# A change to a kernel

A Trainium2 kernel in raw Bass. Each change is traced through the code before it is run; then its result is given, and at the end why.

## The inputs

From the reference program:

~~~python
D_MODEL = 1024
BATCH = 1
SEQ = 512
DEPTH = 1
N_META = 16
HEAD_DIM = 64
SWA_Q_HEADS = D_MODEL // (2 * HEAD_DIM)
SWA_KV_HEADS = max(SWA_Q_HEADS // 4, 1)
SWA_GROUP = SWA_Q_HEADS // SWA_KV_HEADS
FOX_HEADS = D_MODEL // (2 * HEAD_DIM)
SWA_Q_W = SWA_Q_HEADS * HEAD_DIM
SWA_KV_W = SWA_KV_HEADS * HEAD_DIM
FOX_W = FOX_HEADS * HEAD_DIM
D_MIX = SWA_Q_W + FOX_W
OFF_QA = SWA_Q_W
OFF_KA = OFF_QA + SWA_KV_W
OFF_VA = OFF_KA + SWA_KV_W
OFF_QB = OFF_VA + FOX_W
OFF_KB = OFF_QB + FOX_W
OFF_VB = OFF_KB + FOX_W
D_PROJ = OFF_VB + FOX_HEADS
WINDOW = 128
BLOCK = 128
N_BUCKETS = 32
MAX_DISTANCE = 128
D_FF = -(-8 * D_MODEL // (3 * 256)) * 256
EPS = 1e-6
NEG_INF = -1e30
CHUNK = 64
A_HEADS = 8
A_DK = 128
A_DV = 128
A_QK = A_HEADS * A_DK
A_V = A_HEADS * A_DV
CONV_W = 4
CONV_CH = 2 * A_QK + A_V
B_HEADS = 8
B_DK = 128
B_DV = 128
B_K = B_HEADS * B_DK
B_V = B_HEADS * B_DV
IN_SPLITS = (A_QK, A_QK, A_V, A_HEADS, A_HEADS, A_V, B_K, B_V, B_K, B_V, D_MODEL, D_MODEL)
def setup_inputs(seed=0):
    out = dict(first_inputs(seed))
    for name, value in second_inputs(seed + 1).items():
        if name != "x":
            out[name + "_2"] = value
    return out
def setup_inputs(seed=0):
    import zlib
    import numpy as np
    out = dict(_drawn_inputs(seed))
    spreads = {}
    factors = {'sinks': 8.0,
     'norm1_2': 4.811,
     'a_onorm_2': 19.729,
     'b_lower_bound_2': 31.036,
     'b_onorm_2': 64.0,
     'norm2_2': 30.224,
     'final_norm_2': 8.08}
    for name, (base, spread) in spreads.items():
        noise = np.random.default_rng([zlib.crc32(name.encode()), seed]).standard_normal(out[name].shape)
        drawn = base * np.exp(spread * noise) if base else spread * noise
        out[name] = jnp.asarray(drawn.astype(out[name].dtype))
    for name, factor in factors.items():
        out[name] = (out[name] * factor).astype(out[name].dtype)
    return out
~~~

## The kernel

This version passes the check below. Parts that the changes do not touch are left out, as marked.

~~~python
from contextlib import ExitStack
import numpy as np
import concourse.bass as bass
from concourse import mybir
F32 = mybir.dt.float32
F32R = mybir.dt.float32r
I32 = mybir.dt.int32
U32 = mybir.dt.uint32
ALU = mybir.AluOpType
ACT = mybir.ActivationFunctionType
AX = mybir.AxisListType.X
P = 128
# ... lines 13 to 46 left out
PAIR = 2
# ... lines 48 to 50 left out
STREAM = [("in1", DENSE_IN + 3 * PAIR + MIXED_IN), ("out1", 8), ("gate_up", 2 * FT), ("down", DT * DOWN_CH),
          ("a_q", 8), ("a_k", 8), ("a_v", 8), ("a_gate", 8), ("branch_a", 8), ("g_a", 8),
          ("b_f", 8), ("b_q", 8), ("b_i", 8), ("b_gate", 8), ("branch_b", 8), ("g_b", 8),
          ("out2", 8), ("pq", 16)]
# ... lines 55 to 57 left out
for _name, _n in STREAM:
    TILE[_name] = _at
    _at += {"in1": DENSE_IN + 3 + MIXED_IN, "gate_up": 0, "down": DT, "b_i": 8 // PAIR}.get(_name, _n)
FIRST_OF = {}
_at = 0
for _name, _n in STREAM:
    FIRST_OF[_name] = _at
    _at += _n
CONV0, CONV1 = FIRST_OF["a_q"], FIRST_OF["a_gate"]
# ... lines 67 to 85 left out
def build(nc, xT, weights, params, beta_alpha_w, consts, toeplitz, sinks, keys, final_norm, experts, out):
    with ExitStack() as ctx:
        def sb(name, shape, dt=F32):
            return ctx.enter_context(nc.sbuf_tensor(name, shape, dt))
        def sem(name):
            return ctx.enter_context(nc.semaphore(name))
# ... lines 92 to 106 left out
        at_n = at_hi + PAIR * D
        at_arena = at_n + DT * L
        ring_r, w_hi, n_hi, *slots_r = second_names(
            ("ring_r", 0, RING * DT, P), ("w_hi", at_hi, PAIR * DT, P), ("n_hi", at_n, DT, L),
            *[(f"slot{n}_r", at_arena + n * DT * SEQ, DT, SEQ) for n in range(8)])
        ring_r = ring_r[:, :, :].rearrange("p (c k) m -> p c k m", k=DT)
        w_hi = w_hi[:, :, :].rearrange("p (c k) m -> p c k m", k=DT)
# ... lines 114 to 122 left out
        w_hi_f = sb("w_hi_f", [P, PAIR, DT, P])
# ... lines 124 to 137 left out
        level_mask = const("level").rearrange("p (l i) -> p l i", i=P)
        sel = const("sel").rearrange("p (h i) -> p h i", i=P)
        conv_w = param("conv").rearrange("p (t j) -> p t j", j=4)
        w_f = param("w_f").rearrange("p (k h) -> p k h", h=H)
        slot = DT * SEQ
        flat_h = h_all[:, :, :].rearrange("p k t -> p (k t)")
        def region(at, *shape):
            n = int(np.prod(shape))
            v = arena[:, at:at + n] if at < 8 * slot else flat_h[:, at - 8 * slot:at - 8 * slot + n]
            if len(shape) == 2:
                v = v.rearrange("p (a b) -> p a b", b=shape[1])
            if len(shape) == 3:
                v = v.rearrange("p (a b c) -> p a b c", b=shape[1], c=shape[2])
            return v
        B = [at * slot for at in range(9)]
        query_w = region(at_query_w, QUERY_W * DT, P).rearrange("p (c k) m -> p c k m", k=DT)
        at = 0
        q1 = region(at, 8, L); at += 8 * L
        k1 = region(at, 5, 2 * L).rearrange("p t (s c) -> p t s c", s=2); at += 10 * L
        v1 = region(at, 5, 640); at += 5 * 640
        at_mix = at
        mix1 = region(at, DT, L); at += DT * L
        bias_wr = region(at - DT * L, H, 2 * WIN)
        bias_mr = region(at - DT * L + H * 2 * WIN, 5, H, META)
        bias_w = region(at, H, 2 * WIN); at += H * 2 * WIN
        bias_m = region(at, 5, H, META); at += 5 * H * META
        f_row, f_abs, negcum, ones_row = (region(at + i * L, L) for i in range(4))
        toe_c, toe_r = region(at, TOE), region(at + 4 * L, TOE)
        prob = region(at, 3, 2 * (L + 2)).rearrange("p n (s c) -> p n s c", s=2); at += 6 * (L + 2)
        sink = region(at, H); at += H
        rstd = region(at, L)
        full1 = region(at + L, DT, L)
        neg = region(at, H, L); at += H * L
        logit = [region(at, 2, L + 2), region(8 * slot, 2, L + 2)]; at += 2 * (L + 2)
        assert at <= 8 * slot - DT * L
        at = 8 * slot + 2 * (L + 2)
        probT = region(at, 2, 5, 2 * P).rearrange("p n t (s q) -> p n t s q", s=2); at += 4 * 5 * P
        assert at <= 8 * slot + DT * L
        rstd2 = region(B[4] + slot // 2, SEQ)
        neg_own = gtmp[:, :, :].rearrange("p a b -> p (a b)")[:, 0:H * P].rearrange("p (h k) -> p h k", h=H)
        y1_squares = region(8 * slot - DT * L, DT, L)
        y1 = region(0, DT, L)
        ff = region(DT * L, FT, SEQ)
        squares2 = n_all[:, :, :].rearrange("p k t -> p (k t)")[:, 0:DT * SEQ].rearrange("p (k t) -> p k t", t=SEQ)
        rstd_ff = region(8 * slot - DT * L - SEQ, SEQ)
        assert DT * L + 2 * FT * SEQ <= 8 * slot - DT * L - SEQ
        def tokens(n):
            return region(B[n], DT, SEQ)
        def parts(n):
            return slots_r[n][:, :, :]
        def blocks(n):
            return region(B[n], TT, H, P)
        cx = region(B[8], 2, SEQ + 4)
        acc = region(B[8] + 2 * (SEQ + 4), 2, SEQ)
        rows, rowG = (region(B[8] + 4 * SEQ + 8 + i * SEQ, SEQ) for i in range(2))
        rowX, rowY = gtmp[:, 0, 0:SEQ], gtmp[:, 1, 0:SEQ]
        glast = sb("glast", [P, H, NC])
        state = sel
        vnew = sb("vnew", [P, H, P])
        rowT = vnew[:, 0:TT, :]
        rowE = vnew[:, TT:H, :].rearrange("p a b -> p (a b)")
        w_ba = vnew[:, :, :].rearrange("p a b -> p (a b)")[:, 0:DT * (32 + H)].rearrange("p (k h) -> p k h", h=32 + H)
        fin_g = vnew[:, :, :].rearrange("p a b -> p (a b)")
        lbound = sb("lbound", [P, 4, H])
        consts_in = sem("consts_in")
        ones_in = sem("ones_in")
        params_in = sem("params_in")
        x_in = [sem(f"x_in{i}") for i in range(2)]
        sq_first = sem("sq_first")
        keys_in = sem("keys_in")
        h_moved = sem("h_moved")
        toe_out = sem("toe_out")
        bias_in = sem("bias_in")
        chunk_in = [sem(f"chunk_in{i}") for i in range(RING)]
        query_w_in = sem("query_w_in")
        chunk_done = sem("chunk_done")
        hi_ready = sem("hi_ready")
        w_ready = sem("w_ready")
        w_low_dve = sem("w_low_dve")
        v_low_dve = sem("v_low_dve")
        query_low = sem("query_low")
        full_ready = sem("full_ready")
        gate_scaled = sem("gate_scaled")
        xhi_ready = sem("xhi_ready")
        low_moved = sem("low_moved")
        ff_upper = sem("ff_upper")
        ff_product = sem("ff_product")
        evac = sem("evac")
        value_bank = sem("value_bank")
        phase = sem("phase")
        pe_link = sem("pe_link")
        act_link = sem("act_link")
        dve_link = sem("dve_link")
        sq_ready = sem("sq_ready")
        sq_summed = sem("sq_summed")
        h_ready = sem("h_ready")
        sumsq_ready = sem("sumsq_ready")
        rstd_ready = sem("rstd_ready")
        norm_ready = sem("norm_ready")
        toe_ready = sem("toe_ready")
        f_ready = sem("f_ready")
        f_act = sem("f_act")
        f_dve = sem("f_dve")
        scores_ready = sem("scores_ready")
        scores_taken = sem("scores_taken")
        logits_ready = sem("logits_ready")
        exp_done = sem("exp_done")
        probs_ready = sem("probs_ready")
        probsT_ready = sem("probsT_ready")
        probsT_taken = sem("probsT_taken")
        mixed = sem("mixed")
        mixed_taken = sem("mixed_taken")
        keys_zeroed = sem("keys_zeroed")
        neg_ready = sem("neg_ready")
        neg_taken = sem("neg_taken")
        gated = sem("gated")
        ff_done = sem("ff_done")
        conv_in = sem("conv_in")
        conv_done = sem("conv_done")
        silu_done = sem("silu_done")
        s = {name: sem(name) for name in (
            "rows_out", "rows_in", "l2_sq", "l2_sum", "l2_rstd", "l2_done", "small_mm", "row_act", "row_dve", "rowT_ready",
            "rowT_taken", "bc_ready", "bc_taken", "glast_taken", "dec_set", "dec_exp", "kk_ready", "kk_taken", "kq_ready", "kq_taken",
            "tr_ready", "tr_taken", "inv_first", "inv_set", "inv_t", "inv_t_taken", "inv_x", "inv_x_taken", "inv_mask",
            "inv_turn", "inv_turn_taken",
            "uw_ready", "uw_taken", "ks_ready", "vnew_ready", "kv_ready", "os_ready", "o_taken", "state_ready",
            "lev_diff", "lev_exp", "lev_k", "lev_q", "lev_mm", "lev_taken", "lev_block", "hb_dve", "hb_act",
            "gain_set", "tok_sum", "sc_mm", "sc_taken", "idx_ready", "gate_in", "gate_exp", "tok_mm", "tok_out",
            "dots", "gelu", "coef", "gates_set", "diag", "v_used", "y_ready", "y_act", "y_out", "stored")}
        uv_in = [sem(f"uv_in{i}") for i in range(UV)]
        uv_first = [sem(f"uv_first{i}") for i in range(8)]
        OFF_RING = FIRST_OF["pq"] + RING
        def home(n):
            if OFF_RING <= n < OFF_RING + QUERY_W:
                c = n - OFF_RING
                return query_w[:, c], query_w_r[:, c], query_w_in, 16 * (c + 1)
            p = n if n < OFF_RING else n - QUERY_W
            return ring[:, p % RING], ring_r[:, p % RING], chunk_in[p % RING], 16 * (p // RING + 1)
        block = ctx.enter_context(nc.Block())
        def meet(eng, n):
            eng.drain().then_inc(phase, 1)
            eng.wait_ge(phase, 3 * n)
        ITEMS = [(tt, 0, pair) for pair in range(4) for tt in range(1, TT + 1)]
        ITEMS += [(tt, 1, pair) for tt in range(1, TT) for pair in range(2)]
        ITEMS += [(tt, 1, pair) for tt, pair in ((3, 2), (4, 0), (3, 3), (4, 1), (2, 2), (4, 2), (2, 3), (4, 3), (1, 2), (1, 3))]
        MIXED = [(0, 2), (0, 3), (1, 0), (1, 1), (1, 2), (1, 3)]
        MIXED_AT = [(n, j) for n in range(22) for j in range(2 if n < 16 or n % 3 == 0 else 3)]
        assert len(MIXED_AT) == MIXED_IN * DT
        MIXED_END = {MIXED_AT[DT * j + DT - 1]: j for j in range(MIXED_IN)}
        def mixed_before(kind, pair):
            return 1 + DENSE_IN + 3 + MIXED.index((kind, pair)) + 1 if (kind, pair) in MIXED else 0
        def item(n):
            tt, kind, pair = ITEMS[n]
            q0, qn = META + P * (tt - 1), P
            first = max(1, tt - 1) if kind == 0 else 1
            tiles = [(t, META + P * (t - 1)) for t in range(first, tt + 1)]
            keys = k1[:, 0] if kind == 0 else k1[:, 1 + pair]
            heads = slice(pair, pair + 5, 4) if kind == 0 else slice(2 * pair, 2 * pair + 2)
            return tt, kind, pair, q0, qn, tiles, P * len(tiles), q1[:, pair + 4 * kind, q0:q0 + qn], keys, heads
        FIRST = META + 3 * P
        QUERIES = (0, 1)
# ... lines 299 to 328 left out
        EARLY = 5
        CHUNK_AT = [(0, 1), (3, 4), (5, 6), (8, 10), (12, 13), (15, 17), (18, 20), (22, 24), (27, 29), (31, 33), (35, 37)]
        HALF_AT = {CHUNK_AT[h // 2][h % 2]: h for h in range(2 * (16 - EARLY))}
        LOWER_AT = {CHUNK_AT[c][1] + 2: EARLY + c + PAIR for c in range(16 - EARLY - PAIR)}
        LOWER_AT[0] = EARLY + 1
        BY_DVE = FIRST_OF["pq"] + EARLY - 1
# ... lines 335 to 338 left out
        TOP_AT = {}
        for _p, _first, _pairs in ((1, 0, 5), (2, 8, 5), (3, 22, 7), (4, 39, 7), (5, 47, 9), (6, 57, 7)):
            for _i in range(STEPS):
                _slot = _i * 2 * _pairs // STEPS
                TOP_AT.setdefault((_first + _slot // 2, _slot % 2), []).append((_p, _i))
        for n in range(PARTS, NPARTS - 2):
            for _after, _steps in ((2, (0, 1, 2)), (5, (3, 4, 5)), (8, (6, 7, 8)), (11, (9,)), (14, (10, 11))):
                TOP_AT[n * PART // 2 + _after, 1] = [(n + 3, _i) for _i in _steps]
        GATE_AT = {pair: _p for (pair, _), _steps in TOP_AT.items() for _p, _i in _steps if _i == 8}
        def piece(p):
            n = max(0, p - 1)
            heads = slice(p, p + 1) if p < 2 else slice(0, 2)
            bank = (6, 5)[p] if p < 2 else 6 + n % 2
            return n // PARTS, n % PARTS, heads, range(2 * heads.start, 2 * heads.stop), bank
        LAST_PAIR = TT * PAIRS // 2 - 1
        def buffer(e):
            n = e - SWITCH
            return (e % UV0, first_rows[e % UV0]) if e < SWITCH else (n % UV, rows_of[n % UV])
        def early_half(columns, m):
            return columns.rearrange("p (n w) -> p n w", w=2 * m)[:, :, 0:m]
        HALF = P // 2
        T_BANKS, X_BANKS, TURN_BANKS = (0, 1, 6), (2, 3, 7), (4, 5)
        KK_BANKS, KQ_BANKS = (4, 7), (5, 6)
        HALVES_AFTER = [0, 2, 2, 2] + [1] * 8 + [2, 0, 0, 0]
        CHUNK_AFTER = {}
        for u in range(len(HALVES_AFTER)):
            for n in range(sum(HALVES_AFTER[:u]), sum(HALVES_AFTER[:u + 1])):
                if n % 2:
                    CHUNK_AFTER[u] = n // 2
        VLOW0 = FIRST_OF["b_i"] + PAIR
        VLOW1 = VLOW0 + 8
        outb, squares = (w_hi_f[:, i, :, :].rearrange("p a b -> p (a b)") for i in range(2))
        hdot = sb("hdot", [P, UV])
        hgel = sb("hgel", [P, UV])
        coef = sb("coef", [P, UV])
        gsum = sb("gsum", [P, 2])
        rstd_tok = sb("rstd_tok", [P, TT])
        @block.sync
        def _(sp):
            sp.wait_ge(x_in[0], 16)
            for j in range(RING):
                sp.dma_start(ring[:, j], weights[j].rearrange("p (k m) -> p k m", m=P)).then_inc(chunk_in[j], 16)
            rounds = (OFF_RING - RING) // RING
            with sp.Fori(0, rounds) as i:
                for j in range(RING):
                    sp.wait_ge(chunk_done, i * RING + (j + 1))
                    sp.dma_start(ring[:, j], weights[bass.ds(i * RING + (RING + j), 1)].rearrange(
                        "o p (k m) -> (o p) k m", m=P)).then_inc(chunk_in[j], 16)
            sp.wait_ge(chunk_done, FIRST_OF["out2"] + 1)
            for n in range(OFF_RING, OFF_RING + QUERY_W):
                sp.dma_start(home(n)[0], weights[n].rearrange("p (k m) -> p k m", m=P)).then_inc(query_w_in, 16)
            for n in range(RING + rounds * RING, CHUNKS):
                if OFF_RING <= n < OFF_RING + QUERY_W:
                    continue
                before = n - RING if n < OFF_RING or n >= OFF_RING + QUERY_W + RING else n - RING - QUERY_W
                sp.wait_ge(chunk_done, before + 1)
                sp.dma_start(home(n)[0], weights[n].rearrange("p (k m) -> p k m", m=P)).then_inc(home(n)[2], 16)
            sp.wait_ge(s["v_used"], SWITCH)
            sp.dma_start(h_all[:, :, META:L], h_rest.ap()).then_inc(h_moved, 16)
            for t in range(TT - 1):
                sp.wait_ge(s["y_out"], t + 1)
                sp.dma_start(out[t * P:(t + 1) * P, :], outb).then_inc(s["stored"], 16)
            for half in range(2):
                cols = slice(half * 512, half * 512 + 512)
                sp.wait_ge(s["y_out"], TT + half)
                sp.dma_start(out[(TT - 1) * P:TT * P, cols], outb[:, cols]).then_inc(s["stored"], 16)
            sp.wait_ge(s["stored"], 16 * (TT + 1))
        @block.tensor
        def _(pe):
            mm, tr = nc.tensor.matmul, nc.tensor.transpose
            count = {"chunk": 0, "evac": 0, "sq": 0, "summed": 0, "norm": 0, "link": 0}
            def through(n):
                pe.drain().then_inc(phase, 1)
            def take():
                n = count["chunk"]
                count["chunk"] += 1
                if CONV0 <= n < CONV1:
                    pe.wait_ge(w_low_dve, n - CONV0 + 1)
                elif VLOW0 <= n < VLOW1:
                    pe.wait_ge(v_low_dve, n - VLOW0 + 1)
                elif n >= BY_DVE:
                    pe.wait_ge(query_low, n - BY_DVE + 1)
                else:
                    pe.wait_ge(w_ready, n + 1 - (CONV1 - CONV0) * (n >= CONV1) - (VLOW1 - VLOW0) * (n >= VLOW1))
                return w_hi[:, n % PAIR], home(n)[1]
            def banks(step=2):
                n = count["evac"]
                count["evac"] += 1
                if n >= 3:
                    pe.wait_ge(evac, n - 2)
                return step * (n % 3)
            def three(out, x, y, start, stop):
                mm(out, x[0], y[0], start=start, stop=False)
                mm(out, x[0], y[1], start=False, stop=False)
                return mm(out, x[1], y[0], start=False, stop=stop)
            def project(tiles, src, width, fresh=False, after=None, step=2, queries=()):
                for n in range(tiles):
                    w = take()
                    b = banks(step)
                    halves = 2 if width > 512 else 1
                    hw = width // halves
                    spans = [slice(META, L)] if n in queries else [slice(half * hw, half * hw + hw) for half in range(halves)]
                    for half, cs in enumerate(spans):
                        for k in range(DT):
                            if fresh and n == 0 and half == 0:
                                count["norm"] += 1
                                pe.wait_ge(norm_ready, count["norm"])
                            last = three(ps[:, b + half, 0:cs.stop - cs.start], [p[:, k, :] for p in w],
                                         [x[:, k, cs] for x in src], k == 0, k == DT - 1)
                    last.then_inc(chunk_done, 1)
                    if after:
                        after(n)
            def token_major(tiles, src, meta, after=None):
                for n in range(tiles):
                    at = count["evac"]
                    count["evac"] += 1
                    if not meta or n == 0:
                        pe.wait_ge(evac, at if n == 0 else at - 1)
                    b = 0 if meta else 4 * (n % 2)
                    for c in range(PAIR):
                        w = [p.rearrange("p (k a) b -> p k (a b)", a=PAIR) for p in take()]
                        groups = [(ps[:, b + t, 0:256], slice(META * meta + t * P, META * meta + (t + 1) * P)) for t in range(TT)]
                        if meta:
                            groups.append((ps[0:META, 6 + n % 2, 0:256], slice(0, META)))
                        for i, (out_, cs) in enumerate(groups):
                            if meta and n and c == 0:
                                pe.wait_ge(value_bank, TT * (n - 1) + min(i + 1, TT))
                                if i == TT and n >= 2:
                                    pe.wait_ge(evac, at - 1)
                            for k in range(DT // PAIR):
                                last = three(out_, [x[:, c * DT // PAIR + k, cs] for x in src], [p[:, k, :] for p in w],
                                             c == 0 and k == 0, c == PAIR - 1 and k == DT // PAIR - 1)
                        last.then_inc(chunk_done, 1)
                        if after:
                            after(PAIR * n + c)
                pe.wait_ge(evac, count["evac"])
            def sum_tile(src, k):
                count["sq"] += 1
                pe.wait_ge(sq_ready, count["sq"])
                width = src.shape[-1]
                halves = 2 if width > 512 else 1
                hw = width // halves
                for half in range(halves):
                    last = mm(ps[:, 6 + half, 0:hw], ones, src[:, k, half * hw:half * hw + hw],
                              start=(k == 0), stop=(k == DT - 1))
                if k == DT - 1:
                    last.then_inc(sumsq_ready, 1)
            def sum_squares(src):
                for k in range(DT):
                    sum_tile(src, k)
            def last_sums(src):
                count["sq"] += DT
                count["summed"] += 1
                pe.wait_ge(sq_summed, (DT - 2) * count["summed"])
                mm(ps[:, 6, :], ones, src[:, 0, :], start=True, stop=False)
                pe.wait_ge(sq_ready, count["sq"])
                mm(ps[:, 6, :], ones, src[:, DT - 1, :], start=False, stop=True).then_inc(sumsq_ready, 1)
            pe.wait_ge(ones_in, 16)
            for k in range(0, DT, 2):
                count["sq"] += 1
# ... lines 499 to 635 left out
            with pe.Fori(0, FT // 2 - 1) as i:
                for j in range(4):
                    w = w_hi[:, (c0 + j) % PAIR], ring_r[:, (c0 + j) % RING]
# ... lines 639 to 870 left out
            def values_half(i, part):
                if part == 0:
                    if i % PAIR == 0:
                        pe.wait_ge(evac, count["evac"])
                        count["evac"] += 1
                    taken_w["now"] = [p.rearrange("p (k a) b -> p k (a b)", a=PAIR) for p in take()]
                w = taken_w["now"]
                for t in (2 * part, 2 * part + 1):
                    for k in range(DT // PAIR):
                        last = three(ps[:, 6 + part, (t % 2) * 256:(t % 2) * 256 + 256],
                                     [x[:, i % PAIR * DT // PAIR + k, t * P:(t + 1) * P] for x in (hi2, parts(7))],
                                     [p[:, k, :] for p in w], i % PAIR == 0 and t % 2 == 0 and k == 0,
                                     i % PAIR == PAIR - 1 and t % 2 == 1 and k == DT // PAIR - 1)
                if part == 1:
                    last.then_inc(chunk_done, 1)
            for lv in range(len(LEVELS) + 1):
                for half in range(2):
# ... lines 888 to 891 left out
                    for t in range(TT):
# ... lines 893 to 895 left out
                        elif n >= LBANKS:
# ... lines 897 to 974 left out
            def by_tokens(t, bank):
                if t == 0:
                    pe.wait_ge(s["gain_set"], DT)
                if t >= 1:
                    pe.wait_ge(evac, TILE["pq"] + 16)
# ... lines 980 to 1012 left out
            pe.wait_ge(evac, TILE["pq"] + 2)
# ... lines 1014 to 1017 left out
            pe.wait_ge(evac, TILE["pq"] + 4)
            key_scores(1)
            pe.wait_ge(s["tok_out"], 2)
            for pair in range(PAIRS // 2):
# ... lines 1022 to 1026 left out
                if pair in SCORES_AT:
                    pe.wait_ge(evac, TILE["pq"] + min(16, 4 * SCORES_AT[pair]))
# ... lines 1029 to 1062 left out
        def _(act):
# ... lines 1064 to 1069 left out
            def upper(n):
                raw, low, landed, count_of = home(n)
                act.wait_ge(landed, count_of)
                if n >= PAIR:
                    act.wait_ge(chunk_done, n - PAIR + 1)
                fn(w_hi[:, n % PAIR], raw, ACT.Copy).then_inc(hi_ready, 1)
# ... lines 1076 to 1261 left out
            def upper_ahead(i, j):
                act.wait_ge(chunk_in[(c0 + j + 2) % RING], (i + ((c0 + j + 2) // RING + 1)) * 16)
                act.wait_ge(chunk_done, i * 4 + (c0 + j + 1))
                fn(w_hi[:, (c0 + j) % PAIR], ring[:, (c0 + j + 2) % RING], ACT.Copy).then_inc(hi_ready, 1)
# ... lines 1266 to 1436 left out
            def outputs(OT, done, roots, low):
                for c in range(NC):
# ... lines 1439 to 1443 left out
                    if c == NC - 1:
                        for k in range(DT):
                            low_part_back(low, k)
# ... lines 1447 to 1506 left out
            for u in range(2 * len(LEVELS) + 2):
# ... lines 1508 to 1518 left out
                if u in CHUNK_AFTER:
                    tile()
                    if CHUNK_AFTER[u] % PAIR == PAIR - 1:
                        n = CHUNK_AFTER[u] // PAIR
                        fn(VI[:, :, PAIR * n:PAIR * n + PAIR, :],
                           ps[:, 6:8, :].rearrange("p b (t h m) -> p (b t) h m", h=PAIR, m=P), ACT.Copy).then_inc(evac, 1)
# ... lines 1525 to 1564 left out
            def take_queries(n):
                fn(qpk[:, n, :], ps[:, 2 + (TILE["pq"] + n) % 3, :], ACT.Copy).then_inc(evac, 1)
# ... lines 1567 to 1628 left out
        def _(dve):
# ... lines 1630 to 1636 left out
            def lower(full, hi, lo):
                count["xhi"] += 1
                dve.wait_ge(xhi_ready, count["xhi"])
                return v.tensor_tensor(lo, full, hi.bitcast(F32), ALU.subtract)
# ... lines 1641 to 1687 left out
            link(v.scalar_tensor_tensor(f_row[0:H, :], f_row[0:H, :], 0.0, f_abs[0:H, :], ALU.min, ALU.subtract))
# ... lines 1689 to 1750 left out
            def lower_ff(k):
                count["xhi"] += 1
                dve.wait_ge(xhi_ready, count["xhi"])
                v.scalar_tensor_tensor(low2[:, k, :], hx[:, k, :], param("ln_pre_ffn")[:, k:k + 1],
                                       hi2[:, k, :].bitcast(F32), ALU.mult, ALU.subtract).then_inc(norm_ready, 1)
# ... lines 1756 to 1759 left out
            c0 = FIRST_OF["gate_up"]
            def gated_unit(j, m, gated_at, chunks_at):
# ... lines 1762 to 1773 left out
                v.tensor_tensor(ff_lo[:, m, :], ff[:, m, :], ff_hi[:, m, :].bitcast(F32), ALU.subtract
# ... lines 1775 to 1785 left out
            def weight_low(n):
                dve.wait_ge(hi_ready, n + 1)
                v.tensor_tensor(ring_r[:, n % RING], ring[:, n % RING], w_hi[:, n % PAIR].bitcast(F32), ALU.subtract
# ... lines 1789 to 1799 left out
            def beside(n):
# ... lines 1801 to 1805 left out
                if n == 1:
# ... lines 1807 to 1813 left out
                    v.tensor_tensor(rowX[0:H, :].rearrange("p (c i) -> p c i", i=C), g3[:, :, C - 1:C].to_broadcast([H, NC, C]),
                                    g3, ALU.subtract).then_inc(s["row_dve"], 1)
# ... lines 1816 to 1835 left out
            for n in range(24):
                if n + PAIR < 24:
                    weight_low(CONV0 + n + PAIR)
# ... lines 1839 to 1864 left out
            for g in range(11):
# ... lines 1866 to 1875 left out
                if g >= 3:
                    dve.wait_ge(s["inv_first"], g - 2)
                    v.tensor_tensor(quad(XT, g - 3), ib, quad(XT, g - 3), ALU.subtract).then_inc(s["inv_set"], 1)
# ... lines 1879 to 1881 left out
            for lv in range(1, len(LEVELS)):
# ... lines 1883 to 1885 left out
                for g in range(8):
# ... lines 1887 to 1896 left out
                    v.tensor_tensor(corner, corner, change, ALU.subtract).then_inc(s["inv_x_taken"], 1)
# ... lines 1898 to 1921 left out
            for c in range(NC):
                if c:
                    for g in range(2):
# ... lines 1925 to 1928 left out
                        v.tensor_tensor(vnew[:, 4 * g:4 * g + 4, :], U[:, c, 4 * g:4 * g + 4, :], bank(g), ALU.subtract
# ... lines 1930 to 1955 left out
            v.tensor_tensor(lbound[:, 0, :], p0, lbound[:, 2, :], ALU.subtract)
            v.tensor_tensor(lbound[:, 1, :], p1, lbound[:, 2, :], ALU.subtract)
# ... lines 1958 to 1987 left out
            def diff(u):
# ... lines 1989 to 1991 left out
                if u >= 2 * len(LEVELS):
                    hs = slice(4 * (u % 2), 4 * (u % 2) + 4)
                    b3, e3 = (A[:, hs, :].rearrange("p h (n w) -> p (h n) w", w=C) for A in (BC, E))
                    v.tensor_tensor(e3, b3[:, :, C - 1:C].to_broadcast([P, 4 * NC, C]), b3, ALU.subtract).then_inc(s["lev_diff"], 1)
# ... lines 1996 to 2001 left out
                v.tensor_tensor(e4, b4, ref, ALU.subtract).then_inc(s["lev_diff"], 1)
            def values_low(n):
                dve.wait_ge(hi_ready, n + 1)
                v.tensor_tensor(ring_r[:, n % RING], ring[:, n % RING], w_hi[:, n % PAIR].bitcast(F32), ALU.subtract
# ... lines 2006 to 2052 left out
            for n in range(8):
                g_ = gate("g_b", n)
                link(v.tensor_tensor(g_, YA[:, n, :], g_, ALU.mult))
                v.tensor_tensor(MX[:, n, :], MX[:, n, :], g_, ALU.add).then_inc(evac, 1)
# ... lines 2057 to 2061 left out
            def lower_scaled(n):
                count["xhi"] += 1
                dve.wait_ge(xhi_ready, count["xhi"])
                v.scalar_tensor_tensor(parts(3)[:, n, :], hx[:, n, :], param("norm2")[:, n:n + 1], hi2[:, n, :].bitcast(F32),
                                       ALU.mult, ALU.subtract).then_inc(norm_ready, 1)
            for n in range(8):
                dve.wait_ge(chunk_done, FIRST_OF["out2"] + n + 1)
# ... lines 2069 to 2082 left out
            def best(p, step):
# ... lines 2084 to 2114 left out
                if step == 6:
                    v.tensor_copy(top_f[:, lists.start:lists.stop, :], top_i[:, lists.start:lists.stop, :])
                    link([v.max(best_v[:, h, 0:8], pair_sum[:, h, :]) for h in these][-1])
                    for h in these:
                        v.max_index(pos_u[:, h, 0:8], best_v[:, h, 0:8], pair_sum[:, h, :])
                if step == 7:
                    link([v.match_replace(left[:, h, :], best_v[:, h, 0:8], pair_sum[:, h, :], NEGS) for h in these][-1])
                    link([v.max(best_v[:, h, 8:16], left[:, h, :]) for h in these][-1])
                if step == 8:
                    for h in these:
                        last = v.max_index(pos_u[:, h, 8:16], best_v[:, h, 8:16], left[:, h, :])
                    v.tensor_tensor(gt, best_v[:, heads, :], best_v[:, heads, 0:1].to_broadcast([P, len(these), TOPK]),
                                    ALU.subtract).then_inc(s["gate_in"], 1)
                    link(last)
                if step == 9:
                    posf = pos_u.rearrange("p a b -> p (a b)")[:, qs]
                    v.tensor_scalar(pos_h[:, 0, qs], posf, 4, None, ALU.logical_shift_right)
                    link(v.tensor_scalar(pos_h[:, 1, qs], posf, TOPK - 1, None, ALU.bitwise_and))
                    link(v.tensor_copy(pos_f[:, :, qs], pos_h[:, :, qs]))
                    for half in range(2):
                        last = v.tensor_tensor(hit[:, half, qs, :], pos_f[:, half, qs].unsqueeze(2).to_broadcast([P, qn, TOPK]),
                                               it16.unsqueeze(1).to_broadcast([P, qn, TOPK]), ALU.is_equal)
                    link(last)
                    for half in range(2):
                        for h in these:
                            hp = hit[:, half, h * TOPK:(h + 1) * TOPK, :]
                            last = v.tensor_tensor(hp, hp, top_f[:, 2 * h + half, :].unsqueeze(1).to_broadcast([P, TOPK, TOPK]),
                                                   ALU.mult)
                    link(last)
                if step == 10:
                    dve.wait_ge(s["gate_exp"], p + 1)
                    v.tensor_reduce(gsum[:, heads], gt, AX, ALU.add)
                    link([v.tensor_reduce(e_hl[:, half, qs], hit[:, half, qs, :], AX, ALU.add) for half in range(2)][-1])
                if step == 11:
                    v.reciprocal(gsum[:, heads], gsum[:, heads])
                    link(v.scalar_tensor_tensor(e_hl[:, 0, qs], e_hl[:, 0, qs], float(NKEYS), e_hl[:, 1, qs], ALU.mult, ALU.add))
                    v.tensor_copy(idxu[:, t, part * PART + qs.start:part * PART + qs.stop], e_hl[:, 0, qs]).then_inc(s["idx_ready"], 1)
                    v.tensor_tensor(gt, gt, gsum[:, heads].unsqueeze(2).to_broadcast([P, len(these), TOPK]), ALU.mult
                                    ).then_inc(s["gates_set"], 1)
                    dve.wait_ge(s["gates_set"], p + 1)
            def scale_out(t):
                dve.wait_ge(s["y_act"], t + 1)
                dve.wait_ge(consts_in, 16 * 5)
                if t >= 1:
                    dve.wait_ge(s["stored"], 16 * t)
                if t < TT - 1:
                    v.scalar_tensor_tensor(outb, ps[:, 2 * (t % 2):2 * (t % 2) + 2, :].rearrange("p a b -> p (a b)"),
                                           small[:, 42:43], fin_g, ALU.mult, ALU.mult).then_inc(s["y_out"], 1)
                else:
                    for half in range(2):
                        cols = slice(half * 512, half * 512 + 512)
                        v.scalar_tensor_tensor(outb[:, cols], ps[:, 2 * (t % 2) + half, :], small[:, 42:43], fin_g[:, cols],
                                               ALU.mult, ALU.mult).then_inc(s["y_out"], 1)
            for step in range(STEPS):
                best(0, step)
            def query_weight_low(n):
                raw, low, landed, count_of = home(n)
                dve.wait_ge(hi_ready, n + 1)
                v.tensor_tensor(low, raw, w_hi[:, n % PAIR].bitcast(F32), ALU.subtract).then_inc(query_low, 1)
            query_weight_low(BY_DVE)
            query_weight_low(BY_DVE + 1)
            for pair in range(TT * PAIRS // 2):
                t, of_tile = pair // (PAIRS // 2), pair % (PAIRS // 2)
                both = (2 * pair, 2 * pair + 1)
                if of_tile == 0:
                    dve.wait_ge(s["tok_out"], 2 * t + 2)
                for part in ((both[0:1], both[1:2]) if pair == LAST_PAIR else (both,)):
                    if part[0] == SWITCH:
                        dve.wait_ge(s["gelu"], SWITCH // 2)
                    for e in part:
                        at, rows_ = buffer(e)
                        if e < SWITCH:
                            dve.wait_ge(uv_first[at], 16 * (e // UV0 + 1))
                        else:
                            dve.wait_ge(uv_in[at], 16 * ((e - SWITCH) // UV + 1))
                        last = v.scalar_tensor_tensor(rows_[:, 0:D], rows_[:, 0:D], 1.0, h2tok[t], ALU.mult, ALU.mult,
                                                      accum_out=hdot[:, at:at + 1])
                        if e % 2 == 0:
# ... lines 2193 to 2200 stand in the diff
                    scale_out(t - 1)
            scale_out(TT - 1)
        @block.gpsimd
        def _(pool):
            g_ = nc.gpsimd
            g_.memset(k1, 0.0).then_inc(keys_zeroed, 1)
            def lower(n, wait):
                raw, low, landed, count_of = home(n)
                pool.wait_ge(hi_ready, wait)
                g_.tensor_tensor(low, raw, w_hi[:, n % PAIR].bitcast(F32), ALU.subtract
                                 ).then_inc(w_ready, 1)
            def lower_all(first, last):
                up, down = first + (-first) % RING, last - last % RING
                for n in range(first, up):
                    lower(n, n + 1)
                with pool.Fori(0, (down - up) // RING) as i:
                    for j in range(RING):
                        lower(j, i * RING + (up + j + 1))
                for n in range(down, last):
                    lower(n, n + 1)
            values_at = FIRST_OF["b_i"]
            lower_all(0, CONV0)
            lower_all(CONV1, values_at + PAIR)
            E, KQ, QB = tokens(0), tokens(8), tokens(6)
            for u in range(2 * len(LEVELS)):
                hs = slice(4 * (u % 2), 4 * (u % 2) + 4)
                pool.wait_ge(s["lev_exp"], u + 1)
                if u >= 2:
                    pool.wait_ge(s["lev_mm"], TT * (u + 1))
                late = [A[:, hs, :].rearrange("p h (n w) -> p (h n) w", w=2 * LEVELS[u // 2])[:, :, LEVELS[u // 2]:]
                        for A in (KQ, QB, E)]
                g_.tensor_tensor(*late, ALU.mult).then_inc(s["lev_q"], 1)
            queries_at = FIRST_OF["pq"]
            lower_all(values_at + 8 + PAIR, queries_at + 4)
            def gather(e, rows, landed):
                if e == 0:
                    pool.wait_ge(s["idx_ready"], 1)
                elif e == TOPK:
                    pool.wait_ge(s["idx_ready"], 2)
                elif e % PART == 0:
                    pool.wait_ge(s["idx_ready"], e // PART + 2)
                t, col = e // PAIRS, e % PAIRS
                g_.indirect_dma_start(rows, None, experts, bass.IndirectOffsetOnAxis(ap=idxu[:, t, col:col + 1], axis=0)
                                      ).then_inc(landed, 16)
            for pair in range(SWITCH // 2):
                for e in (2 * pair, 2 * pair + 1):
                    if e >= UV0:
                        pool.wait_ge(s["v_used"], e - UV0 + 1)
                    if e == 6:
# ... lines 2250 to 2255 stand in the diff
                n = e - SWITCH
                if 4 <= n < UV:
                    pool.wait_ge(s["v_used"], SWITCH - UV0 + n - 3)
                if n >= UV:
                    pool.wait_ge(s["v_used"], e - UV + 1)
                gather(e, rows_of[n % UV], uv_in[n % UV])
def shape_constants():
    con = np.zeros((P, CONST_W), np.float32)
    def put(name, value, rows=P):
        a, b = CONST[name]
        con[:rows, a:b] = value.reshape(rows, b - a)
    j, i = np.arange(P)[:, None], np.arange(P)[None, :]
    put("ident", (j == i).astype(np.float32))
    put("flip", (j + i == P - 1).astype(np.float32))
    put("ones", np.ones((P, P), np.float32))
    put("causal", np.where(i <= j, np.float32(0), np.float32(NEG)))
    put("decay_causal", np.where(j <= i, np.float32(0), np.float32(NEG)))
    put("level", np.stack([((j // (2 * m) == i // (2 * m)) & (j % (2 * m) < m) & (i % (2 * m) >= m)).astype(np.float32)
                           for m in LEVELS], 1))
    put("sel", np.repeat(np.eye(H, dtype=np.float32)[:, :, None], P, 2), H)
    put("reset", np.tile((np.arange(SEQ) % C != 0).astype(np.float32), (P, 1)))
    put("iota16", np.tile(np.arange(TOPK, dtype=np.float32), (P, 1)))
    def bucket(n):
        exact = BUCKETS // 2
        if n < exact:
            return n
        return min(exact + int(np.log(n / exact) / np.log(MAX_DISTANCE / exact) * (BUCKETS - exact)), BUCKETS - 1)
    toe = np.zeros((P, TOE), np.float32)
    for x in range(TOE_W):
        d = 2 * WIN - 1 - x
        toe[bucket(d) if 0 <= d < WIN else BUCKETS, x] = 1
    for x in range(TOE_M):
        d = L - 1 - x
        toe[bucket(d) if d >= 0 else BUCKETS, TOE_W + x] = 1
    return con, toe
def weight_stream(w_in, w_out, w_gate_up, w_down, w_in2, branch_a, branch_b, w_out2, w_pq):
    def chunks(w, cols=None):
        w = w if cols is None else w[:, cols]
        k, m = w.shape[0] // P, w.shape[1] // P
        return w.reshape(k, P, m, P).transpose(2, 1, 0, 3).reshape(m, P, k * P)
    heads = [4 * half + m for m in range(4) for half in range(2)]
    head_cols = np.concatenate([np.arange(HD * hd, HD * hd + HD) for hd in heads])
    kv = KV * HD
    q = H * HD
    o_ka, o_va, o_qb = q, q + kv, q + 2 * kv
    o_kb, o_vb = o_qb + q, o_qb + 2 * q
    early = 2 * 2 * HD
    tm = np.concatenate([np.arange(o_va, o_qb), np.arange(o_vb, o_vb + q)])
    dense = np.concatenate([head_cols[:early], np.arange(o_ka, o_va), np.arange(o_kb, o_vb)])
    mixed = np.concatenate([head_cols[early:], np.arange(o_qb, o_kb)])
    rows = np.concatenate([head_cols, np.arange(q, 2 * q)])
    gate_up = np.stack([chunks(w_gate_up[:, :DFF]), chunks(w_gate_up[:, DFF:])], 1).reshape(2 * FT, P, D)
    down = np.zeros((DT, DOWN_CH * DT, P, P), np.float32)
    down[:, :FT] = w_down.reshape(FT, P, DT, P).transpose(2, 0, 1, 3)
    down = down.reshape(DT, DOWN_CH, DT, P, P).transpose(0, 1, 3, 2, 4).reshape(DT * DOWN_CH, P, D)
    a = [0, D, 2 * D, 3 * D, 3 * D + 2 * H]
    g0 = a[4]
    sec = lambda n: chunks(w_in2[:, g0 + n * D:g0 + (n + 1) * D])
    def half_deep(w):
        return w.reshape(PAIR, DT // PAIR, P, -1, 256).transpose(3, 0, 2, 1, 4).reshape(-1, P, D)
    v_cols = np.concatenate([w_in[:, tm], np.zeros((D, 128), np.float32)], 1)
    parts = [chunks(w_in, dense), half_deep(v_cols), chunks(w_in, mixed), chunks(w_out[rows]), gate_up, down,
             chunks(w_in2[:, :3 * D]), sec(0), chunks(branch_a), sec(5),
             sec(1), sec(3), half_deep(w_in2[:, g0 + 2 * D:g0 + 3 * D]), sec(4), chunks(branch_b), sec(6), chunks(w_out2), chunks(w_pq)]
    stream = np.concatenate(parts)
    assert stream.shape == (CHUNKS, P, D)
    return stream
def small_parameters(w):
    par = np.zeros((P, PARAM_W), np.float32)
    def put(name, value):
        a, b = PARAM[name]
        value = value.reshape(value.shape[0], b - a)
        par[:value.shape[0], a:b] = value
    cols = lambda x: x.reshape(-1, P).T
    for name, src in (("ln_pre_mix", "ln_pre_mix"), ("ln_post_mix", "ln_post_mix"), ("ln_pre_ffn", "ln_pre_ffn"),
                      ("ln_post_ffn", "ln_post_ffn"), ("norm1", "norm1_2"), ("norm2", "norm2_2"),
                      ("a_onorm", "a_onorm_2"), ("b_onorm", "b_onorm_2")):
        put(name, cols(w[src]))
# ... lines 2334 to 2373 left out
~~~

## The check

Each version is built for the chip and then run in the instruction-level simulator with its race detector on. The run must end, and the outputs must be finite and agree with the reference within bounds. A version can fail by a data race, a semaphore race, a deadlock, NaN or inf, wrong values, a read of memory that it has not written, or a refusal by the build. The simulator fills memory that was never written with NaN and refuses most reads of bytes that still belong to an earlier tile.

## Change 1, to the kernel above

~~~diff
--- before.py
+++ after.py
@@ -2193,8 +2193,6 @@
                             for p, step in TOP_AT.get((pair, 0), ()):
                                 best(p, step)
                     last.then_inc(s["dots"], 1)
-                if pair in LOWER_AT:
-                    query_weight_low(FIRST_OF["pq"] + LOWER_AT[pair])
                 for p, step in TOP_AT.get((pair, 1), ()):
                     best(p, step)
                 if t >= 1 and of_tile == 9:
@@ -2250,6 +2248,11 @@
                         pool.wait_ge(s["gain_set"], DT)
                         pool.wait_ge(h_moved, 48)
                     gather(e, first_rows[e % UV0], uv_first[e % UV0])
+                if pair - 3 in LOWER_AT:
+                    n = FIRST_OF["pq"] + LOWER_AT[pair - 3]
+                    raw, low, landed, count_of = home(n)
+                    pool.wait_ge(hi_ready, n + 1)
+                    g_.tensor_tensor(low, raw, w_hi[:, n % PAIR].bitcast(F32), ALU.subtract).then_inc(query_low, 1)
             pool.wait_ge(s["tok_mm"], TT)
             pool.wait_ge(chunk_done, CHUNKS)
             for e in range(SWITCH, TT * PAIRS):
~~~

### Trace

1. Hunk one removes from the DVE pair loop the call `query_weight_low(FIRST_OF["pq"] + LOWER_AT[pair])`. It touches `ring`, `ring_r` or `query_w`, `w_hi`, `hi_ready` and `query_low`. Hunk two puts the same subtraction on GpSimd, after the two gathers of pool pair `LOWER_AT` key + 3, with the same `.then_inc(query_low, 1)`. No tensor, bank or shape is new.

2. Which chunks move? `LOWER_AT` comes from `CHUNK_AT[c][1] + 2: EARLY + c + PAIR` for c = 0..8, plus key 0. The keys are 0, 3, 6, 8, 12, 15, 19, 22, 26, 31, and the values are 6 to 15. The pool pairs become 3, 6, 9, 11, 15, 18, 22, 25, 29, 34. DVE keeps `query_weight_low(BY_DVE)` and `BY_DVE + 1`, which are pq+4 and pq+5. Twelve chunks still give twelve increments if the pool loop reaches pair 34.

3. Does it? The later gathers wait for `pool.wait_ge(chunk_done, CHUNKS)`. The last query halves lie at pairs 35 and 37. The first loop must therefore supply rows for the pairs before them, or the old kernel would already be stuck. SWITCH itself is left out, but pair 34 is inside the loop on that reasoning. The count closes.

4. Are the operands legal? The operands are SBUF float32 and float32r views, as in pool's existing `lower`. No PSUM is involved. `home(n)` gives raw, low and count. The wait `hi_ready, n + 1` follows `upper(n)`, which itself waits on `landed`, so the raw bytes are present.

5. Can ACT overwrite `w_hi` while pool reads it? `upper(n+2)` waits `chunk_done, n + 1`, and PE reaches that only after `pe.wait_ge(query_low, n - BY_DVE + 1)`. If that count is met by the right increment, pool has finished reading. This depends on whose increments fill the count, checked in step 7.

6. Can pool's later placement deadlock? `uv_first` has eight semaphores, and taking UV0 = 8, pool pair p waits for `v_used >= 2p + 1 - 7`, so pairs through p-4 must be used.
   - First trip: pq+6 at pool pair 3 has e = 6, 7 and needs no `v_used`; PE wants it at pair 3.
   - Next: pq+7 at pool pair 6 needs v_used 6, pairs 0..2; PE wants it at pair 5.
   - Middle: pq+10 at pool pair 15 needs pairs through 11; PE wants it at 15.
   - Last: pq+15 at pool pair 34 needs pairs through 30; PE wants it at 35.

   Pool also passes idx waits at e = 16 (pair 8), e = 32 (pair 16) and e = 64 (pair 32). Steps for p = 1 end by pair 4, for p = 2 by pair 12 and for p = 3 by pair 28. No cycle appears; the value matmuls' exact lag on PE is left out.

7. Who may increment `query_low`, and in what order? DVE gives pq+4 and pq+5, intended values 1 and 2. Pool gives pq+6, intended value 3. PE's take of pq+5 waits for `query_low >= 2`. Before the change all twelve increments came from DVE in queue order. Now pool's first one needs:
   - `idx_ready >= 1`, from `best(0, 11)`, which is before both DVE lowerings;
   - `gain_set` and `h_moved`, at e = 6;
   - `hi_ready >= pq + 7`.

   The last comes from `upper(pq+6)`, waiting `chunk_done >= pq + 5`, meaning PE finished pq+4. That took only `query_low >= 1`.

8. Does any of these require DVE's pq+5 lowering? It reads the other `w_hi` half, and its increment is required only by PE's take of pq+5. `upper(pq+6)` does not wait for that. With pq+4 done the count is 1; if pool finishes pq+6 first it becomes 2, and PE may read the low part of pq+5 while DVE still writes it. The printed waits leave this open. The place of `upper(pq+6)` in ACT's stream is left out; behind a wait for pair 0's `dots` it would order the two. Independent engines are ordered only through semaphores, as the Trainium skill's architecture overview says.

9. Do the later increments mix? Pool's pq+7 comes behind `v_used >= 6`, which needs DVE's `dots` for pairs 0..2, and DVE issues those after its pq+5 lowering; from there only pool increments, each needing an earlier chunk done. The kernel elsewhere separates `w_ready`, `w_low_dve` and `v_low_dve` by engine, whereas this count is now shared.

10. Weighing: counts, operands and slack close. The open fault is PE's `query_low >= 2`, which either DVE's pq+5 or pool's pq+6 increment can meet. It is schedule dependent in data but visible to a race detector. The forecast is a semaphore race, with doubt kept for the omitted ACT order.

Verdict before the run: it fails with a semaphore race (chance of passing: 36 in 100).

### Result

The version failed with a semaphore race.

~~~text
SemaphoreRace: Pool (I-19051) increments semaphore 120:query_low from 2 to 3 and is not ordered after PE (I-7805)'s wait for it >= 2, which can be met by DVE (I-16767) (incremented it to 2) and also by this update: on hardware the wait may pass after either.
~~~

## Trying a fix

Steps 7 and 8 found it. PE (I-7805) is the take of pq+5, DVE (I-16767) its lowering, Pool (I-19051) the add for pq+6. Pool's update must follow DVE's second; `n - BY_DVE` is 2 there, and later names Pool's previous update.

~~~diff
--- before.py
+++ after.py
@@ -2253,4 +2253,5 @@
                     raw, low, landed, count_of = home(n)
                     pool.wait_ge(hi_ready, n + 1)
+                    pool.wait_ge(query_low, n - BY_DVE)
                     g_.tensor_tensor(low, raw, w_hi[:, n % PAIR].bitcast(F32), ALU.subtract).then_inc(query_low, 1)
             pool.wait_ge(s["tok_mm"], TT)
~~~

Pool's update to 3 now follows both DVE updates, the ones PE's wait for 2 counts. DVE lowers pq+5 before its pair loop and needs no gather for it, so the new wait should close no cycle. The total stays twelve, and PE's expected counts and the semaphore total do not change. What remains is a fault the race hid, such as a deadlock from the later pool pairs or an ordering in left-out PE or ACT lines. Chance of passing: 84 in 100.

The patched version passed the check.

The patched version passes, so the two DVE updates now precede Pool's first, and the later pool pairs close no cycle in the simulator; it was not run on a chip. The patch cures the fault. Its price is that Pool, and the gathers queued behind it, wait for DVE's pq+5 lowering. Another place to mend is `take()`, with a count for Pool's chunks apart from DVE's.

## Why change 1 failed

The rule that decides the case: a wait for a count must not be open to an increment that it did not count, unless that increment is ordered after the wait or after the increments that the wait counted. The Trainium skill's architecture overview says that engines synchronize only through semaphores. Before the change all twelve increments came from DVE in queue order, so a count of 2 always meant that pq+5 was done.

On a chip, should Pool finish first, PE could read pq+5's low part while DVE is still writing it; that harm is possible but not run.

The trace in hindsight. Steps 7 and 8 decided it, and both hold. Recounted: ten moved chunks, pq+6 to pq+15, at pool pairs 3 to 34; two stay on DVE. Step 8 left ACT's order open because its lines are left out; the message settles that nothing there orders Pool's increment after PE's wait. Step 3 inferred SWITCH, and step 6 took eight first buffers and left PE's lag open. The patched version keeps the same placement and ends, with PE still waiting for twelve `query_low` increments, so in the simulator the loop reaches pair 34 and the placement does not deadlock; the value of UV0 stays unprinted. Step 9's claim that later increments do not mix fits the message, which names only the wait for 2.

To carry over. When part of a series of increments on one semaphore moves to another engine, find each wait whose value the new engine's increment could fill early. Check that the program orders that increment after it or after the increments it counts, or give the moved part its own semaphore and recount its waits.
